# A change to a kernel

A Trainium2 kernel in raw Bass. Each change is traced through the code before it is run; then its result is given, and at the end why.

## The inputs

From the reference program:

~~~python
D_MODEL = 1024
BATCH = 1
SEQ = 512
DEPTH = 4
DEC_BATCH = 8
DEC_SEQ = 1
PAST_LEN = 256
PAGE_SIZE = 128
N_MIXERS = 3
POOL_WINDOWS = (2, 4, 8, 16)
N_POOL_GROUPS = len(POOL_WINDOWS)
POOL_GROUP = D_MODEL // N_POOL_GROUPS
POOL_HIST = max(POOL_WINDOWS) - 1
CONV_WIDTH = 31
CONV_HIST = CONV_WIDTH - 1
N_HEADS = 8
HEAD_DIM = D_MODEL // N_HEADS
QK_DIM = HEAD_DIM // 2
D_FF = -(-8 * D_MODEL // (3 * 256)) * 256
QBLOCK = 128
NORM_EPS = 1e-6
MASK_VALUE = -1e30
N_POOL_LAYERS = len(range(0, DEPTH, N_MIXERS))
N_CONV_LAYERS = len(range(1, DEPTH, N_MIXERS))
N_ATTN_LAYERS = len(range(2, DEPTH, N_MIXERS))
kernel_name = "pool_conv_diffattn_hybrid_step"
~~~

The reference program's inputs, by name, type and shape:

~~~text
x_prompt: float32 [1, 512, 1024]
x_sample: float32 [8, 1, 1024]
state_pool: float32 [2, 8, 15, 1024]
state_conv: float32 [1, 8, 30, 1024]
cache_k: float32 [1, 20, 128, 8, 2, 64]
cache_v: float32 [1, 20, 128, 8, 128]
page_table: int32 [8, 2]
norm_mix: float32 [4, 1024]
norm_ffn: float32 [4, 1024]
pool_w: float32 [2, 4, 256, 256]
pool_scale: float32 [2, 1024]
conv_w_in: float32 [1, 1024, 2048]
conv_b_in: float32 [1, 2048]
conv_dw: float32 [1, 31, 1024]
conv_dw_b: float32 [1, 1024]
conv_ln_g: float32 [1, 1024]
conv_ln_b: float32 [1, 1024]
conv_w_out: float32 [1, 1024, 1024]
conv_b_out: float32 [1, 1024]
attn_w_qkv: float32 [1, 1024, 3072]
attn_q_norm: float32 [1, 64]
attn_k_norm: float32 [1, 64]
attn_lq1: float32 [1, 64]
attn_lk1: float32 [1, 64]
attn_lq2: float32 [1, 64]
attn_lk2: float32 [1, 64]
attn_subln: float32 [1, 128]
attn_w_o: float32 [1, 1024, 1024]
ffn_w_gate: float32 [4, 1024, 2816]
ffn_w_up: float32 [4, 1024, 2816]
ffn_w_down: float32 [4, 2816, 1024]
~~~

## The kernel

This version passes the check below. Parts that the changes do not touch are left out, as marked.

~~~python
import math
from contextlib import ExitStack
import numpy as np
import concourse.bass as bass
from concourse import mybir
F32 = mybir.dt.float32
F32R = mybir.dt.float32r
I32 = mybir.dt.int32
ALU = mybir.AluOpType
ACT = mybir.ActivationFunctionType
AX = mybir.AxisListType
P = 128
D = 1024
KT = D // P
SEQ, DEC = 512, 8
T = SEQ + DEC
# ... lines 17 to 19 left out
HEADS, QK = 8, 64
PAST, PAGE = 256, 128
WINDOWS = (2, 4, 8, 16)
HIST_P, HIST_C, TAPS = 15, 30, 31
EPS = 1e-6
LAMBDA_INIT = 0.8 - 0.6 * math.exp(-0.3 * 2)
SCALE = QK ** -0.5
# ... lines 27 to 31 left out
UNIT, TILE = {}, {}
_u = _m = 0
for _name, _units, _tiles in ORDER:
    UNIT[_name], TILE[_name] = _u, _m
    _u, _m = _u + _units, _m + _tiles
UNITS = _u
V_MIX, V_FFN, V_PSCALE, V_BIN, V_DWB, V_LNG, V_LNB, V_BOUT, V_DW, V_QN, V_KN, V_SUB = (
    0, 32, 64, 80, 96, 104, 112, 120, 128, 376, 377, 378)
C_ID, C_BLK, C_DIST, C_POS, C_CNT = 0, 128, 256, 768, 1024
N_CONST = C_CNT + 64
class At:
    def __init__(self, start, step=0, i=None):
        self.start, self.step, self.i = start, step, i
# ... lines 45 to 57 left out
def tile_of(t, m):
    if m.i is None:
        return t[:, m.start, :]
    return t[:, bass.ds(m.v, 1), :].rearrange("p o c -> p (o c)")
XIN = {1: 0, 2: 1, 3: 2, 4: 3, 5: 4, 7: 5}
# ... lines 63 to 68 stand in the diff
    c[:, C_ID:C_ID + P] = np.eye(P)
    c[0:QK, C_BLK:C_BLK + QK] = 1.0 / QK
    c[QK:P, C_BLK + QK:C_BLK + P] = 1.0 / QK
# ... lines 72 to 78 left out
def trunk_step(nc, x_prompt, x_sample, state_pool, state_conv, cache_k, cache_v, page_table,
# ... lines 80 to 86 left out
    with ctx:
        place = [16512]
        def fixed(name, shape, dt=F32):
# ... lines 90 to 92 left out
        def overlay(start):
            at = [start]
            def take(name, shape, dt=F32):
                t = nc.alloc_sbuf_tensor_at(name, shape, dt, offset=at[0])
                at[0] += (4 * int(np.prod(shape[1:])) + 31) // 32 * 32
                take.end = at[0]
                return t
            return take
        x = fixed("x", [P, KT, T])
# ... lines 102 to 107 stand in the diff
        sq = fixed("sq", [P, 2, T])
        raw = fixed("raw", [P, 4, 1024])
# ... lines 110 to 112 left out
        vec = fixed("vec", [P, 379])
# ... lines 114 to 116 left out
        sub_gain = fixed("sub_gain", [P, 1])
        stage = fixed("stage", [TAIL_C, D])
        qs, ks, vs = (fixed(n, [P, HEADS, DEC]) for n in ("qs", "ks", "vs"))
        temps_at = place[0]
        take = overlay(temps_at)
# ... lines 122 to 126 left out
        take = overlay(arena_at)
# ... lines 128 to 131 left out
        ident = const[:, C_ID:C_ID + P]
        blk = const[:, C_BLK:C_BLK + P]
        take = overlay(arena_at)
# ... lines 135 to 139 left out
        take = overlay(arena_at)
        mix_hi = take("mix_hi", [P, KT, T], F32R)
        mix_lo = take("mix_lo", [P, KT, T], F32R)
        mixer_at = take.end
        take = overlay(mixer_at)
# ... lines 145 to 151 left out
        assert take.end <= arena_end
        take = overlay(mixer_at)
        glu = take("glu", [P, KT, HIST_C + T])
# ... lines 155 to 163 stand in the diff
        q_raw, k_raw, v_raw, qn, kn, ln_q, ln_k = (
            take(n, [P, T]) for n in ("q_raw", "k_raw", "v_raw", "qn", "kn", "ln_q", "ln_k"))
# ... lines 166 to 173 stand in the diff
        t_buf = take("t_buf", [P, SEQ])
        aT = take("aT", [P, SEQ])
# ... lines 176 to 179 left out
        small_at = take.end
# ... lines 181 to 183 left out
        row_inv = take("row_inv", [P, 2, 2])
        o_max = take("o_max", [P, 4, HEADS])
        o_inv = take("o_inv", [P, 4, HEADS])
        o_ss = take("o_ss", [P, 4, HEADS])
# ... lines 188 to 206 stand in the diff
        a_dec = nc.alloc_sbuf_tensor_at("a_dec", [R, PAST + 1], F32, offset=xin_at)
        t_dec = nc.alloc_sbuf_tensor_at("t_dec", [R, PAST + 1], F32, offset=xin_at + 1056)
        aT_dec = nc.alloc_sbuf_tensor_at("aT_dec", [P, 2, R], F32, offset=xin_at + 2112)
# ... lines 210 to 215 stand in the diff
        bank6 = nc.alloc_psum_tensor("bank6", [P, 512], F32)
        bank7 = nc.alloc_psum_tensor("bank7", [P, 512], F32)
        bank = [bank6, bank7]
        def sem(name):
            return ctx.enter_context(nc.semaphore(name))
        landed = [sem(f"landed{s}") for s in range(4)]
        split_hi, split_lo = sem("split_hi"), sem("split_lo")
        units_done = sem("units_done")
        tile_done = sem("tile_done")
        evacuated = sem("evacuated")
# ... lines 226 to 228 left out
        tp_full, tp_taken = sem("tp_full"), sem("tp_taken")
        sg_ready, h_ready, h_hi_ok, h_lo_ok = sem("sg_ready"), sem("h_ready"), sem("h_hi_ok"), sem("h_lo_ok")
        const_in, rows_in, lam_in, hist_in = sem("const_in"), sem("rows_in"), sem("lam_in"), sem("hist_in")
        ready0 = sem("ready0")
# ... lines 233 to 239 stand in the diff
        qkn_ready, t_ready, t_taken = sem("qkn_ready"), sem("t_ready"), sem("t_taken")
        qk_ready, s_taken, max_ready, exp_done, a_ready, at_ready, at_taken, pv_done = (
            sem(n) for n in ("qk_ready", "s_taken", "max_ready", "exp_done", "a_ready", "at_ready", "at_taken", "pv_done"))
# ... lines 243 to 252 stand in the diff
        rows_s_full, rows_s_taken, os_col_ok, os_full, os_in_ok, os_sq_ok, os_scaled, os_back = (
            sem(n) for n in ("rows_s_full", "rows_s_taken", "os_col_ok", "os_full", "os_in_ok", "os_sq_ok",
                             "os_scaled", "os_back"))
        roots_in, roots_ok, o_scaled, o_back, lam_sums, lam_exps = (
            sem(n) for n in ("roots_in", "roots_ok", "o_scaled", "o_back", "lam_sums", "lam_exps"))
# ... lines 258 to 265 left out
        def _(sp):
# ... lines 267 to 318 left out
            for i in range(KT):
                for half in range(2):
                    load(At(UNIT["conv_in"] + 2 * i + half), tiles(conv_w_in[0], 0, KT, slice(half * D + i * P, half * D + (i + 1) * P)))
                if i == 0:
                    sp.wait_ge(units_done, UNIT["conv_in"])
                    for t in range(2):
                        sp.dma_start(chist_rows[:, t, :], state_conv[0, 4 * t:4 * t + 4].rearrange("b j d -> (b j) d")).then_inc(hist_in, 16)
# ... lines 326 to 358 stand in the diff
            load_pool(1)
            sp.wait_ge(units_done, UNIT["pool1"])
            sp.dma_start(hist_rows[:], state_pool[1].rearrange("b j d -> (b j) d")).then_inc(hist_in, 16)
# ... lines 362 to 365 left out
        def _(pe):
# ... lines 367 to 461 left out
            def conv_mixer():
                u, m0 = UNIT["conv_in"], TILE["conv_in"]
                for i in range(KT):
# ... lines 465 to 470 left out
                    if i == 1:
                        pe.wait_ge(hist_in, 48)
                        for b in range(4):
                            batch(TP["conv"] + b, [(240 * k + 120 * t, chist_rows[:, t, (2 * b + k) * P:(2 * b + k + 1) * P])
                                                   for k in range(2) for t in range(2)])
                pe.wait_ge(glu_ready, KT)
# ... lines 477 to 487 stand in the diff
                    pe.wait_ge(csq, k + 1)
                    for h in range(2):
                        last = pe.matmul(pair[:, h, 0:HALF], avg[:], glu[:, k, h * HALF:(h + 1) * HALF],
# ... lines 491 to 497 left out
            def attention():
# ... lines 499 to 541 left out
                def mix_values(g, piece):
# ... lines 543 to 546 left out
                    for off, i in PIECES[piece]:
                        for j in range(i + 1):
# ... lines 549 to 554 stand in the diff
                    if h == 0:
                        first_unit(At(u), At(m0), 4, XIN[4])
                    elif h < HEADS:
# ... lines 558 to 566 left out
                    for j in (1, 2):
# ... lines 568 to 572 left out
                            stats(2 * h + j - 1)
# ... lines 574 to 604 stand in the diff
                pe.wait_ge(new_prod_ok, 1)
# ... lines 606 to 637 stand in the diff
            pe.wait_ge(ready0, 2)
            pe.wait_ge(const_in, 16 * N_CONST_LOADS)
            for t, n in enumerate((P, P, 123)):
# ... lines 641 to 654 left out
        def _(act):
            seq = [0]
            def step(ins):
                seq[0] += 1
                ins.then_inc(act_seq, 1)
                act.wait_ge(act_seq, seq[0])
# ... lines 661 to 735 left out
                        down(i)
# ... lines 737 to 745 stand in the diff
                        act.wait_ge(glu_ready, i - 1)
                    act.activation(gate_s[:, i % 2, :], act_in[:, 1, :], ACT.Sigmoid,
                                   bias=vec[:, V_BIN + KT + i:V_BIN + KT + i + 1]).then_inc(gate_ready, 1)
                    if i == 1:
# ... lines 750 to 758 stand in the diff
                act.wait_ge(cvar, 1)
                step(act.activation(halves(lnb[:]), pair[:, :, 0:HALF], ACT.Ln, bias=eps[:]))
                act.activation(sq[:, 0, :], lnb[:], ACT.Exp, scale=-0.5).then_inc(crstd, 1)
                for k in range(KT):
                    act.wait_ge(cnorm, k + 1)
                    act.activation(conv[:, k, :], glu[:, k, 0:T], ACT.Silu, scale=vec[:, V_LNG + k:V_LNG + k + 1],
                                   bias=vec[:, V_LNB + k:V_LNB + k + 1]).then_inc(cact, 1)
# ... lines 766 to 770 left out
            def attention():
# ... lines 772 to 797 left out
                for h in range(HEADS + 2):
# ... lines 799 to 832 left out
                    if h < HEADS:
# ... lines 834 to 848 stand in the diff
                                         accum_out=m_dec[:, 4 + c:5 + c])
                ins.then_inc(dec_exp_ok, 1)
                act.wait_ge(a_dec_full, 1)
                act.activation(aT_dec[:].rearrange("p j r -> p (j r)"), bank6[:, 0:2 * R], ACT.Copy).then_inc(aT_dec_ok, 1)
# ... lines 853 to 866 stand in the diff
            split(At(0))
            split(At(1))
            for t, n in enumerate((P, P, 123)):
# ... lines 870 to 886 left out
        def _(dve):
            seq = [0]
            def step(ins):
                seq[0] += 1
                ins.then_inc(dve_seq, 1)
                dve.wait_ge(dve_seq, seq[0])
# ... lines 893 to 1004 left out
            def conv_mixer():
# ... lines 1006 to 1030 stand in the diff
                    dve.wait_ge(gate_ready, i + 1)
# ... lines 1032 to 1053 stand in the diff
                    dve.scalar_tensor_tensor(halves(x[:, i, :]), accumulator(At(i)), vec[:, V_BOUT + i:V_BOUT + i + 1],
                                             halves(x[:, i, :]), ALU.add, ALU.add).then_inc(evacuated, 1)
                    split(At(u + i + 2))
                    next_low(XIN[3], At(i), V_FFN + 8)
            def attention():
# ... lines 1059 to 1071 left out
                def maxima(g, piece):
# ... lines 1073 to 1076 left out
                    for off, i in PIECES[piece]:
                        for c in range(2):
                            w, j = (i + 1) * P, i % 2
                            last = dve.tensor_tensor_reduce(
                                out=s_buf[:, c, off:off + w], in0=pair[:, c, off:off + w], in1=bias_h[:, g % 2, SEQ - w:SEQ],
                                scale=1.0, scalar=-3e38, op0=ALU.add, op1=ALU.max, accum_out=row_scl[:, c, j:j + 1])
# ... lines 1083 to 1113 left out
                for h in range(HEADS + 2):
# ... lines 1115 to 1130 left out
                    if h < HEADS:
                        for j, (src, ln, gain, dst) in enumerate(((q_raw, ln_q, V_QN, qn), (k_raw, ln_k, V_KN, kn))):
                            dve.wait_ge(nrm_exp, 2 * h + j + 1)
                            if h:
                                dve.wait_ge(saved_s, 3 * h)
                            dve.scalar_tensor_tensor(dst[:], src[:], vec[:, gain:gain + 1], ln[:], ALU.mult, ALU.mult)\
# ... lines 1137 to 1154 stand in the diff
                step(dve.tensor_scalar(s_dec[:, :, PAST], pair[0:R, 1, 0:2], float(QK), None, ALU.mult))
                step(dve.tensor_reduce(m_dec[:, 0:2], s_dec[:], AX.X, ALU.max))
                dve.tensor_scalar(m_dec[:, 2:4], m_dec[:, 0:2], -SCALE, None, ALU.mult).then_inc(dec_max_ok, 1)
# ... lines 1158 to 1164 left out
                dve.wait_ge(vpage_used, DEC)
                dve.tensor_tensor(os_col[:], pair[:, 0, 0:R], new_dec[:], ALU.add).then_inc(os_col_ok, 1)
                dve.wait_ge(os_full, 1)
                step(dve.tensor_reduce(m_dec[:, 11:12], pair[0:R, 1, 0:P], AX.X, ALU.max, apply_absolute_value=True))
# ... lines 1169 to 1209 stand in the diff
                    dve.tensor_tensor(halves(x[:, i, :]), accumulator(At(i)), halves(x[:, i, :]), ALU.add).then_inc(evacuated, 1)
# ... lines 1211 to 1215 left out
            for j in range(2):
                dve.tensor_tensor_reduce(out=lam_tmp[:, 0:QK], in0=lam_rows[:, 2 * j, :], in1=lam_rows[:, 2 * j + 1, :],
                                         scale=1.0, scalar=0.0, op0=ALU.mult, op1=ALU.add,
# ... lines 1219 to 1234 left out
        def _(pool_e):
# ... lines 1236 to 1252 left out
            for q in range(2):
                store_stage(TP[f"pool{q}"] + 4, HIST_P, pool_state_p[q, 0], pool_state_s[q, :, HIST_P - 1, :])
                add_squares(6 * q + 1)
# ... lines 1256 to 1261 stand in the diff
                k_out = k_rows_p[0, 0].rearrange("(b p) h c d -> p b h (c d)", p=P)
                v_out = v_rows_p[0, 0].rearrange("(b p) h d -> p b h d", p=P)
                pool_e.wait_ge(units_done, UNIT["qkv"])
                for h in range(HEADS + 1):
                    if h < HEADS:
# ... lines 1267 to 1273 left out
                        pool_e.tensor_copy(qs[:, h, :], qn[:, SEQ:T]).then_inc(saved_s, 1)
                        pool_e.tensor_copy(ks[:, h, :], kn[:, SEQ:T]).then_inc(saved_s, 1)
                    if h:
                        g = h - 1
# ... lines 1278 to 1283 stand in the diff
                          .then_inc(stored, 16)
                    pool_e.dma_start(v_rows_s[0, :, 0, h, :], vs_rows_sb[h * DEC:(h + 1) * DEC, :]).then_inc(stored, 16)
# ... lines 1286 to 1315 left out
    for name, shape in OUTPUTS:
# ... lines 1317 to 1320 left out
~~~

## The check

Each version is built for the chip and then run in the instruction-level simulator with its race detector on. The run must end, and the outputs must be finite and agree with the reference within bounds. A version can fail by a data race, a semaphore race, a deadlock, NaN or inf, wrong values, a read of memory that it has not written, or a refusal by the build. The simulator fills memory that was never written with NaN and refuses most reads of bytes that still belong to an earlier tile. The race detector takes semaphore waits and drains, with what follows from them, as order. Queue order serves between TensorE's matmuls and transposes, except in the row-tile case below; on another engine it does not order a compute instruction's write after an earlier compute instruction's read, whatever the distance. It also counts as data races, when nothing orders them, two engines on one PSUM bank and 32-partition quadrant, reads included; two matmuls from different row tiles of one tiling mode into one bank and quadrant; and two Pool instructions in which different Q7 cores both read or both write the same 16 partitions, the cores being counted from each operand's start partition. A wait on an engine's compute instruction covers its earlier compute instructions. Most reads of SBUF or PSUM bytes last written under another tensor's name are refused, padding included.

## Change 1, to the kernel above

~~~diff
--- before.py
+++ after.py
@@ -63,6 +63,7 @@
 PIECES = (((0, 0), (P, 1)), ((0, 2),), ((0, 3),))
 MIX = {"pool0": 0, "conv": 4, "attn": 12, "pool1": 21}
 N_CONST_LOADS = 1 + 10 + 5
+DVE_TILES, POOL_TILES, PE_TILE = (1, 3, 5, 7), (0, 2, 4), 6
 STORED = {"pool0": 2, "conv": 4, "attn": 4 + 2 * HEADS, "pool1": 6 + 2 * HEADS, "end": 6 + 2 * HEADS + 2 * KT}
 def constants():
     c = np.zeros((P, N_CONST), np.float32)
@@ -102,6 +103,7 @@
         xin_at = place[0]
         xin_hi = fixed("xin_hi", [P, KT, T], F32R)
         xin_lo = fixed("xin_lo", [P, KT, T], F32R)
+        rstd_at = place[0]
         rstd = fixed("rstd", [P, T])
         lnb = fixed("lnb", [P, T])
         sqacc = fixed("sqacc", [P, T])
@@ -155,9 +157,12 @@
         conv = take("conv", [P, KT, T])
         hist_c = take("hist_c", [P, KT, DEC, TAPS])
         chist_rows = take("chist_rows", [4 * HIST_C, 2, D])
+        prod_p = take("prod_p", [P, 3, SEQ])
         assert take.end <= arena_end
         x_out = nc.alloc_sbuf_tensor_at("x_out", [P, 4, T], F32, offset=temps_at)
-        prod_s = nc.alloc_sbuf_tensor_at("prod_s", [P, DEC, TAPS], F32, offset=temps_at + 5 * 4 * T)
+        prod_s = nc.alloc_sbuf_tensor_at("prod_s", [P, KT // 2, DEC, TAPS], F32, offset=temps_at + 5 * 4 * T)
+        assert KT // 2 * DEC * TAPS <= 2 * T
+        diag = nc.alloc_sbuf_tensor_at("diag", [P, 4, P], F32, offset=temps_at + 4 * 4 * T)
         act_in = g_buf
         gate_s = sg_buf
         take = overlay(temps_at)
@@ -166,8 +171,7 @@
         assert take.end <= arena_at
         take = overlay(mixer_at)
         o_tok = take("o_tok", [P, 4, HEADS, P])
-        k_page0 = take("k_page0", [P, 2, D])
-        v_page0 = take("v_page0", [P, 2, D])
+        v_page = [take(f"v_page{n}", [P, 2, D]) for n in range(2)]
         head_at = take.end
         s_buf = take("s_buf", [P, 2, SEQ])
         a_buf = take("a_buf", [P, SEQ])
@@ -188,19 +192,15 @@
         o_tmp = take("o_tmp", [P, 3, 4 * HEADS])
         assert take.end <= arena_end, take.end - arena_end
         take = overlay(head_at)
-        k_page1 = take("k_page1", [P, 2, D])
-        v_page1 = take("v_page1", [P, 2, D])
-        assert take.end <= small_at
+        v_page += [take(f"v_page{n}", [P, 2, D]) for n in range(2, 4)]
         ks_rows_sb = take("ks_rows_sb", [HEADS * DEC, P])
         vs_rows_sb = take("vs_rows_sb", [HEADS * DEC, P])
         os_tok = take("os_tok", [HEADS * DEC, P])
         os_sq = take("os_sq", [HEADS * DEC, P])
         assert take.end <= small_at, take.end - small_at
-        k_page, v_page = [k_page0, k_page1], [v_page0, v_page1]
         R = HEADS * DEC
         take = overlay(temps_at)
-        kT = take("kT", [P, 2, D])
-        q_diag = take("q_diag", [P, R, 2])
+        k_prod = take("k_prod", [P, 2, 2, D // 2])
         s_cols = take("s_cols", [P, 2, R, 2])
         s_dec = take("s_dec", [R, 2, PAST + 1])
         assert take.end <= temps_at + 7 * 4 * T
@@ -210,6 +210,9 @@
         os_col = nc.alloc_sbuf_tensor_at("os_col", [P, R], F32, offset=xin_at + 2624)
         m_dec = nc.alloc_sbuf_tensor_at("m_dec", [R, 16], F32, offset=xin_at + 2880)
         new_dec = nc.alloc_sbuf_tensor_at("new_dec", [P, R], F32, offset=xin_at + 2944)
+        take = overlay(xin_at + 3520)
+        k_page = [take(f"k_page{n}", [P, 2, D]) for n in range(3)]
+        assert take.end <= rstd_at
         y_sb = nc.alloc_sbuf_tensor_at("y_sb", [P, KT, SEQ + P], F32, offset=xin_at)
         acc = nc.alloc_psum_tensor("acc", [P, 4, 512], F32)
         pair = nc.alloc_psum_tensor("pair", [P, 2, 512], F32)
@@ -233,7 +236,10 @@
         stored, moved = sem("stored"), sem("moved")
         act_seq, dve_seq, pool_seq = sem("act_seq"), sem("dve_seq"), sem("pool_seq")
         hn_ready, diff_ready, mix_hi_ok, mix_lo_ok = sem("hn_ready"), sem("diff_ready"), sem("mix_hi_ok"), sem("mix_lo_ok")
-        glu_ready, gate_ready, conv_ready = sem("glu_ready"), sem("gate_ready"), sem("conv_ready")
+        glu_ready, gate_ready = sem("glu_ready"), sem("gate_ready")
+        conv_dve_ready, conv_pe_ready, conv_s_ready = sem("conv_dve_ready"), sem("conv_pe_ready"), sem("conv_s_ready")
+        prod_ready, prod_added = sem("prod_ready"), sem("prod_added")
+        diag_ready, diag_used = sem("diag_ready"), sem("diag_used")
         cmean, cent, csq, cvar, crstd, cnorm, cact = (
             sem(n) for n in ("cmean", "cent", "csq", "cvar", "crstd", "cnorm", "cact"))
         nsq_ready, nrm_ready, nrm_ln, nrm_exp = sem("nsq_ready"), sem("nrm_ready"), sem("nrm_ln"), sem("nrm_exp")
@@ -243,10 +249,10 @@
         bias_ready, o_taken, osq_done, oss_done, saved_s = (
             sem(n) for n in ("bias_ready", "o_taken", "osq_done", "oss_done", "saved_s"))
         rows_stored = [sem(f"rows_stored{s}") for s in range(2)]
-        kpage_in = [sem(f"kpage_in{s}") for s in range(2)]
-        vpage_in = [sem(f"vpage_in{s}") for s in range(2)]
-        qdiag_ready, kT_full, kT_a, kT_d, page_used, vpage_used = (
-            sem(n) for n in ("qdiag_ready", "kT_full", "kT_a", "kT_d", "page_used", "vpage_used"))
+        kpage_in = [sem(f"kpage_in{s}") for s in range(3)]
+        vpage_in = [sem(f"vpage_in{s}") for s in range(4)]
+        q_all_ready, kpage_used, vpage_used, factors_ok = (
+            sem(n) for n in ("q_all_ready", "kpage_used", "vpage_used", "factors_ok"))
         s_cols_ok, new_prod_ok, s_rows_full, dec_max_ok, dec_exp_ok, a_dec_ok, a_dec_full, aT_dec_ok = (
             sem(n) for n in ("s_cols_ok", "new_prod_ok", "s_rows_full", "dec_max_ok", "dec_exp_ok", "a_dec_ok",
                              "a_dec_full", "aT_dec_ok"))
@@ -326,33 +332,35 @@
             for i in range(KT):
                 load(At(UNIT["conv_out"] + i), tiles(conv_w_out[0], 0, KT, slice(i * P, (i + 1) * P)))
             load_ffn(1)
+            def page(dst, cache, b, landed_sem):
+                for j in range(2):
+                    r = sp.value_load(page_table[b:b + 1, j:j + 1], min_val=0, max_val=cache.shape[1] - 1)
+                    sp.dma_start(dst[:, j, :], cache[0, bass.ds(r, 1)].rearrange("o p h d -> p (o h d)")).then_inc(landed_sem, 16)
             for h in range(HEADS):
                 for j in range(3):
                     load(At(UNIT["qkv"] + 3 * h + j), tiles(attn_w_qkv[0], 0, KT, slice(j * D + h * P, j * D + (h + 1) * P)))
+                if h == 0:
+                    sp.wait_ge(units_done, UNIT["qkv"])
+                    for b in range(2):
+                        page(v_page[b], cache_v, b, vpage_in[b])
             for i in range(4):
                 load(At(UNIT["w_o"] + i), tiles(attn_w_o[0], 0, KT, slice(i * P, (i + 1) * P)))
-            def page(dst, cache, b, s, landed_sem, free=None):
-                for j in range(2):
-                    at_b = page_table[b:b + 1, j:j + 1] if isinstance(b, int) else page_table[bass.ds(b, 1), j:j + 1]
-                    r = sp.value_load(at_b, min_val=0, max_val=cache.shape[1] - 1)
-                    if free is not None and j == 0:
-                        sp.wait_ge(*free)
-                    sp.dma_start(dst[s][:, j, :], cache[0, bass.ds(r, 1)].rearrange("o p h d -> p (o h d)")).then_inc(landed_sem[s], 16)
             ck = cache_k.rearrange("l n p h c d -> l n p h (c d)")
+            sp.wait_ge(units_done, UNIT["w_o"])
+            for b in range(3):
+                page(k_page[b], ck, b, kpage_in[b])
             sp.wait_ge(pv_done, 3 * HEADS)
             sp.wait_ge(oss_done, HEADS)
             for s in range(2):
                 sp.wait_ge(rows_stored[s], 16 * HEADS)
-            for b in range(2):
-                page(k_page, ck, b, b, kpage_in)
-            for b in range(2):
-                page(v_page, cache_v, b, b, vpage_in)
-            with sp.Fori(0, DEC // 2 - 1) as i:
-                for s in range(2):
-                    page(k_page, ck, i * 2 + (s + 2), s, kpage_in, (page_used, i * 2 + (s + 1)))
-            with sp.Fori(0, DEC // 2 - 1) as i:
-                for s in range(2):
-                    page(v_page, cache_v, i * 2 + (s + 2), s, vpage_in, (vpage_used, i * 2 + (s + 1)))
+            for b in range(2, 4):
+                page(v_page[b], cache_v, b, vpage_in[b])
+            for b in range(3, DEC):
+                sp.wait_ge(kpage_used, b - 2)
+                page(k_page[b % 3], ck, b, kpage_in[b % 3])
+            for b in range(4, DEC):
+                sp.wait_ge(vpage_used, b - 3)
+                page(v_page[b % 4], cache_v, b, vpage_in[b % 4])
             for i in range(4, KT):
                 load(At(UNIT["w_o"] + i), tiles(attn_w_o[0], 0, KT, slice(i * P, (i + 1) * P)))
             load_ffn(2)
@@ -477,11 +485,22 @@
                 for b in range(2):
                     tails(TP["conv"] + 4 + b, glu, SEQ, TAIL_C, b)
                 pe.wait_ge(rstd_ready, 3)
-                for k in range(KT):
-                    pe.wait_ge(conv_ready, k + 1)
+                for w in range(TAPS):
+                    pe.wait_ge(diag_ready, w + 1)
+                    last = pe.matmul(pair[:, 0, :], diag[:, w % 4, :], glu[:, PE_TILE, w:w + SEQ],
+                                     start=w == 0, stop=w == TAPS - 1)
+                    last.then_inc(diag_used, 1)
+                pe.wait_ge(conv_s_ready, 2)
+                pe.wait_ge(conv_pe_ready, 1)
+                order = [1, 3, 0, 2, 6, 5, 7, 4]
+                for j, k in enumerate(order):
+                    if k in DVE_TILES:
+                        pe.wait_ge(conv_dve_ready, DVE_TILES.index(k) + 1)
+                    elif k in POOL_TILES:
+                        pe.wait_ge(prod_added, (TAPS - 1) * (POOL_TILES.index(k) + 1))
                     for h in range(2):
                         last = pe.matmul(pair[:, h, 0:HALF], avg[:], conv[:, k, h * HALF:(h + 1) * HALF],
-                                         start=k == 0, stop=k == KT - 1)
+                                         start=j == 0, stop=j == KT - 1)
                 last.then_inc(cmean, 1)
                 pe.wait_ge(cent, KT)
                 for k in range(KT):
@@ -549,6 +568,13 @@
                             last = pe.matmul(bank7[:, i * P:(i + 1) * P], aT[:, off + j * P:off + (j + 1) * P],
                                              v_tok[:, g % 2, j, :], start=j == 0, stop=j == i)
                     last.then_inc(pv_done, 1)
+                def turn_back(h):
+                    pe.wait_ge(o_scaled, h + 1)
+                    if h:
+                        pe.wait_ge(mix_lo_ok, MIX["attn"] + h)
+                    for b in range(4):
+                        last = pe.transpose(bank6[:, b * P:(b + 1) * P], o_tok[:, b, h, :], ident)
+                    last.then_inc(o_back, 1)
                 pe.wait_ge(tp_taken, TP["conv"] + 6)
                 for h in range(HEADS + 2):
                     n = 3 * h
@@ -574,31 +600,23 @@
                         if 1 <= h <= HEADS:
                             mix_values(h - 1, j - 1)
                             scores(h - 1, j)
-                pe.wait_ge(qdiag_ready, 1)
-                pe.wait_ge(s_taken, 3 * HEADS)
-                pe.wait_ge(evacuated, TILE["w_o"])
-                with pe.Fori(0, DEC // 2) as i:
-                    for s in range(2):
-                        pe.wait_ge(kpage_in[s], i * 32 + 32)
-                        for j, to in enumerate((pair, acc)):
-                            for h in range(HEADS):
-                                last = pe.transpose(to[:, h // 4, (h % 4) * P:(h % 4 + 1) * P],
-                                                    k_page[s][:, j, h * P:(h + 1) * P], ident)
-                            last.then_inc(kT_full, 1)
-                        for j in range(2):
-                            pe.wait_ge(kT_a, i * 4 + (2 * s + j + 1))
-                            pe.wait_ge(kT_d, i * 4 + (2 * s + j + 1))
-                            for h in range(HEADS):
-                                last = pe.matmul(bank6[:, bass.ds(i * 4 + (j * R + h * DEC + s) * 2, 2)],
-                                                 kT[:, j, h * P:(h + 1) * P],
-                                                 q_diag[:, bass.ds(i * 2 + (h * DEC + s), 1), :].rearrange("p o c -> p (o c)"),
-                                                 start=True, stop=True)
-                        last.then_inc(page_used, 1)
+                pe.wait_ge(saved_s, 3 * HEADS)
                 pe.wait_ge(o_taken, HEADS)
                 for j, src in enumerate((ks, vs)):
                     last = pe.transpose(bank7[0:R, j * P:(j + 1) * P], src[:].rearrange("p h b -> p (h b)"), ident)
                 last.then_inc(rows_s_full, 1)
-                pe.wait_ge(s_cols_ok, 1)
+                pe.wait_ge(evacuated, TILE["w_o"])
+                for b in range(DEC):
+                    if b >= 2:
+                        pe.wait_ge(kpage_used, b - 1)
+                    for h in range(HEADS):
+                        last = pe.matmul(acc[:, 2 * (b % 2) + h // 4, (h % 4) * P:(h % 4 + 1) * P],
+                                         qs[:, h, b:b + 1].to_broadcast([P, P]), ident, start=True, stop=True)
+                    last.then_inc(q_all_ready, 1)
+                    if b:
+                        turn_back(b - 1)
+                turn_back(HEADS - 1)
+                pe.wait_ge(s_cols_ok, DEC)
                 for c in range(2):
                     for j in range(2):
                         pe.transpose(pair[0:R, 0, (c * 2 + j) * P:(c * 2 + j + 1) * P], s_cols[:, j, :, c], ident)
@@ -606,32 +624,26 @@
                 pe.matmul(pair[0:R, 1, 0:2], new_dec[:], blk[:, 0:P:QK], start=True, stop=True).then_inc(s_rows_full, 1)
                 pe.wait_ge(a_dec_ok, 1)
                 pe.wait_ge(rows_s_taken, 2)
+                pe.wait_ge(mix_lo_ok, MIX["attn"] + HEADS)
                 for j in range(2):
                     pe.transpose(bank6[:, j * R:(j + 1) * R], a_dec[:, j * PAGE:(j + 1) * PAGE], ident[0:R, 0:R])
                 pe.matmul(bank7[:, 0:R], a_dec[:, PAST:PAST + 1].to_broadcast([R, P]), ident[0:R, 0:R],
                           start=True, stop=True).then_inc(a_dec_full, 1)
                 pe.wait_ge(aT_dec_ok, 1)
-                with pe.Fori(0, DEC // 2) as i:
-                    for s in range(2):
+                with pe.Fori(0, DEC // 4) as i:
+                    for s in range(4):
                         pe.wait_ge(vpage_in[s], i * 32 + 32)
                         for h in range(HEADS):
                             for j in range(2):
-                                last = pe.matmul(pair[:, 0, bass.ds(i * 2 + (h * DEC + s), 1)],
+                                last = pe.matmul(pair[:, 0, bass.ds(i * 4 + (h * DEC + s), 1)],
                                                  v_page[s][:, j, h * P:(h + 1) * P],
-                                                 aT_dec[:, j, bass.ds(i * 2 + (h * DEC + s), 1)],
+                                                 aT_dec[:, j, bass.ds(i * 4 + (h * DEC + s), 1)],
                                                  start=j == 0, stop=j == 1)
                         last.then_inc(vpage_used, 1)
                 pe.wait_ge(os_col_ok, 1)
                 pe.transpose(pair[:R, 1, 0:P], os_col[:], ident).then_inc(os_full, 1)
                 pe.wait_ge(os_scaled, 1)
                 pe.transpose(bank7[:, 0:R], os_tok[:], ident[0:R, 0:R]).then_inc(os_back, 1)
-                for h in range(HEADS):
-                    pe.wait_ge(o_scaled, h + 1)
-                    if h:
-                        pe.wait_ge(mix_lo_ok, MIX["attn"] + 1 + h)
-                    for b in range(4):
-                        last = pe.transpose(bank6[:, b * P:(b + 1) * P], o_tok[:, b, h, :], ident)
-                    last.then_inc(o_back, 1)
                 pe.wait_ge(mix_lo_ok, MIX["attn"] + 1 + HEADS)
                 for i in range(KT):
                     unit(At(UNIT["w_o"] + i), At(TILE["w_o"] + i), mix_hi, mix_lo)
@@ -737,9 +749,26 @@
             def conv_mixer():
                 u, m0 = UNIT["conv_in"], TILE["conv_in"]
                 token_scale(2)
+                def tap(w, i):
+                    return vec[:, V_DW + w * KT + i:V_DW + w * KT + i + 1]
+                def products(f0, f1):
+                    for f in range(f0, min(f1, TAPS * len(POOL_TILES))):
+                        t, w = divmod(f, TAPS)
+                        i = POOL_TILES[t]
+                        if w == 0:
+                            act.wait_ge(glu_ready, i + 1)
+                            act.activation(conv[:, i, 0:SEQ], glu[:, i, 0:SEQ], ACT.Identity, scale=tap(0, i),
+                                           bias=vec[:, V_DWB + i:V_DWB + i + 1]).then_inc(prod_ready, 1)
+                        else:
+                            p = (TAPS - 1) * t + w - 1
+                            if p >= 3:
+                                act.wait_ge(prod_added, p - 2)
+                            act.activation(prod_p[:, p % 3, :], glu[:, i, w:w + SEQ], ACT.Copy, scale=tap(w, i)).then_inc(prod_ready, 1)
                 for i in range(KT):
                     n = At(u + 2 * i)
                     split(n + 2)
+                    if i:
+                        products(8 * i - 4, 8 * i)
                     split(n + 3)
                     act.wait_ge(evacuated, m0 + 2 * i + 2)
                     if i >= 2:
@@ -750,9 +779,19 @@
                         for b in range(4):
                             take_batch(TP["conv"] + b, hist_c[:, 2 * b:2 * b + 2, :, 0:HIST_C],
                                        bank[b % 2][:, 0:480].rearrange("p (k b j) -> p k b j", k=2, b=DEC))
+                    products(8 * i, 8 * i + 4)
                 act.wait_ge(stored, 16 * STORED["pool0"])
                 for b in range(2):
                     take_batch(TP["conv"] + 4 + b, stage[0:TAIL_C, 512 * b:512 * b + 512], bank[b % 2][0:TAIL_C, :])
+                for w in range(TAPS):
+                    if w >= 4:
+                        act.wait_ge(diag_used, w - 3)
+                    act.activation(diag[:, w % 4, :], ident, ACT.Copy, scale=tap(w, PE_TILE)).then_inc(diag_ready, 1)
+                    products(8 * KT - 4 + w, 8 * KT - 3 + w)
+                products(8 * KT - 4 + TAPS, TAPS * len(POOL_TILES))
+                act.wait_ge(diag_used, TAPS)
+                act.activation(conv[:, PE_TILE, 0:SEQ], pair[:, 0, :], ACT.Identity,
+                               bias=vec[:, V_DWB + PE_TILE:V_DWB + PE_TILE + 1]).then_inc(conv_pe_ready, 1)
                 for k in range(KT):
                     act.wait_ge(cent, k + 1)
                     act.activation(glu[:, k, 0:T], conv[:, k, :], ACT.Square).then_inc(csq, 1)
@@ -834,15 +873,14 @@
                         norm(2 * h + 1, ln_k)
                     if 1 <= h <= HEADS:
                         exps(g, 2)
-                with act.Fori(0, DEC) as b:
-                    for j, src in enumerate((pair, acc)):
-                        act.wait_ge(kT_full, b * 2 + (j + 1))
-                        act.activation(kT[:, j, 0:512], src[:, 0, :], ACT.Copy).then_inc(kT_a, 1)
-                act.wait_ge(page_used, DEC)
-                act.activation(s_cols[:].rearrange("p j r c -> p (j r c)"), bank6[:, 0:4 * R], ACT.Copy).then_inc(s_cols_ok, 1)
                 act.wait_ge(rows_s_full, 1)
                 act.activation(ks_rows_sb[:], bank7[0:R, 0:P], ACT.Copy).then_inc(rows_s_taken, 1)
                 act.activation(vs_rows_sb[:], bank7[0:R, P:2 * P], ACT.Copy).then_inc(rows_s_taken, 1)
+                act.wait_ge(roots_in, 1)
+                act.activation(o_tmp[:, 0:2, :], o_tmp[:, 0:2, :], ACT.Sqrt).then_inc(roots_ok, 1)
+                for h in range(HEADS):
+                    act.wait_ge(o_back, h + 1)
+                    act.activation(mix_hi[:, h, 0:SEQ], bank6[:, :], ACT.Copy, scale=sub_gain[:]).then_inc(mix_hi_ok, 1)
                 act.wait_ge(dec_max_ok, 1)
                 for c in range(2):
                     ins = act.activation(s_dec[:, c, :], s_dec[:, c, :], ACT.Exp, bias=m_dec[:, 2 + c:3 + c], scale=SCALE,
@@ -853,14 +891,10 @@
                 act.wait_ge(os_in_ok, 1)
                 act.activation(os_sq[:], os_tok[:], ACT.Square, accum_out=m_dec[:, 8:9]).then_inc(os_sq_ok, 1)
                 act.wait_ge(roots_in, 2)
-                act.activation(m_dec[:, 9:11], m_dec[:, 9:11], ACT.Sqrt)
-                act.activation(o_tmp[:, 0:2, :], o_tmp[:, 0:2, :], ACT.Sqrt).then_inc(roots_ok, 1)
+                act.activation(m_dec[:, 9:11], m_dec[:, 9:11], ACT.Sqrt).then_inc(roots_ok, 1)
                 act.wait_ge(os_back, 1)
                 act.activation(mix_hi[:, :, SEQ:T], bank7[:, 0:R].rearrange("p (h b) -> p h b", h=HEADS), ACT.Copy,
                                scale=sub_gain[:]).then_inc(mix_hi_ok, 1)
-                for h in range(HEADS):
-                    act.wait_ge(o_back, h + 1)
-                    act.activation(mix_hi[:, h, 0:SEQ], bank6[:, :], ACT.Copy, scale=sub_gain[:]).then_inc(mix_hi_ok, 1)
                 for i in range(KT):
                     split(At(UNIT["w_o"] + i + 2))
                     updated(5, TILE["w_o"], At(i), i, V_FFN + 16)
@@ -1006,25 +1040,38 @@
                 u, m0 = UNIT["conv_in"], TILE["conv_in"]
                 dve.wait_ge(rstd_ready, 3)
                 step(dve.memset(glu[:, :, 0:HIST_C], 0.0))
-                def taps(i):
-                    def tap(w):
-                        return vec[:, V_DW + w * KT + i:V_DW + w * KT + i + 1]
-                    out = conv[:, i, 0:SEQ]
-                    step(dve.tensor_scalar(out, glu[:, i, 0:SEQ], tap(0), vec[:, V_DWB + i:V_DWB + i + 1], ALU.mult, ALU.add))
-                    for w in range(1, TAPS):
-                        step(dve.scalar_tensor_tensor(out, glu[:, i, w:w + SEQ], tap(w), out, ALU.mult, ALU.add))
-                def sample(i):
-                    step(dve.tensor_copy(hist_c[:, i, :, HIST_C], glu[:, i, HIST_C + SEQ:HIST_C + T]))
-                    w = vec[:, V_DW + i:V_DW + (TAPS - 1) * KT + i + 1:KT].unsqueeze(1).to_broadcast([P, DEC, TAPS])
-                    step(dve.tensor_tensor(prod_s[:], hist_c[:, i], w, ALU.mult))
-                    step(dve.tensor_reduce(conv[:, i, SEQ:T], prod_s[:], AX.X, ALU.add))
-                    dve.tensor_scalar(conv[:, i, SEQ:T], conv[:, i, SEQ:T], vec[:, V_DWB + i:V_DWB + i + 1], None, ALU.add)\
-                       .then_inc(conv_ready, 1)
+                def taps(f0, f1):
+                    for f in range(f0, f1):
+                        t, w = divmod(f, TAPS)
+                        i = DVE_TILES[t]
+                        tap = vec[:, V_DW + w * KT + i:V_DW + w * KT + i + 1]
+                        out = conv[:, i, 0:SEQ]
+                        if w == 0:
+                            ins = dve.tensor_scalar(out, glu[:, i, 0:SEQ], tap, vec[:, V_DWB + i:V_DWB + i + 1], ALU.mult, ALU.add)
+                        else:
+                            ins = dve.scalar_tensor_tensor(out, glu[:, i, w:w + SEQ], tap, out, ALU.mult, ALU.add)
+                        if w < TAPS - 1:
+                            step(ins)
+                        else:
+                            ins.then_inc(conv_dve_ready, 1)
+                def samples(half):
+                    k = slice(4 * half, 4 * half + 4)
+                    step(dve.tensor_copy(hist_c[:, k, :, HIST_C], glu[:, k, HIST_C + SEQ:HIST_C + T]))
+                    w = vec[:, V_DW:V_DW + TAPS * KT].rearrange("p (w k) -> p k w", k=KT)[:, k].unsqueeze(2)\
+                        .to_broadcast([P, KT // 2, DEC, TAPS])
+                    step(dve.tensor_tensor(prod_s[:], hist_c[:, k], w, ALU.mult))
+                    step(dve.tensor_reduce(conv[:, k, SEQ:T], prod_s[:], AX.X, ALU.add))
+                    b = vec[:, V_DWB + 4 * half:V_DWB + 4 * half + 4].unsqueeze(2).to_broadcast([P, KT // 2, DEC])
+                    dve.tensor_tensor(conv[:, k, SEQ:T], conv[:, k, SEQ:T], b, ALU.add).then_inc(conv_s_ready, 1)
                 for i in range(KT):
                     n = At(u + 2 * i)
                     dve.wait_ge(units_done, (n + 1).v)
+                    if i:
+                        dve.wait_ge(glu_ready, i)
                     dve.tensor_tensor(halves(act_in[:, 0, :]), accumulator(At(0)), halves(rstd[:]), ALU.mult).then_inc(evacuated, 1)
                     split(n + 2)
+                    if i >= 2:
+                        taps(10 * i - 15, 10 * i - 10)
                     dve.wait_ge(units_done, (n + 2).v)
                     dve.tensor_tensor(halves(act_in[:, 1, :]), accumulator(At(1)), halves(rstd[:]), ALU.mult).then_inc(evacuated, 1)
                     split(n + 3)
@@ -1032,22 +1079,28 @@
                     dve.wait_ge(evacuated, m0 + 2 * i + 1)
                     dve.scalar_tensor_tensor(glu[:, i, HIST_C:HIST_C + T], act_in[:, 0, :], vec[:, V_BIN + i:V_BIN + i + 1],
                                              gate_s[:, i % 2, :], ALU.add, ALU.mult).then_inc(glu_ready, 1)
-                    dve.wait_ge(glu_ready, i + 1)
-                    taps(i)
-                    if i >= 3:
+                    if i >= 1:
+                        if i == 1 or 10 * i - 10 == TAPS:
+                            dve.wait_ge(glu_ready, i + 1)
+                        taps(10 * i - 10, 10 * i - 5)
+                    if i == 3:
                         dve.wait_ge(tp_taken, TP["conv"] + 4)
-                        for k in range(0 if i == 3 else i, i + 1):
-                            sample(k)
+                        dve.wait_ge(glu_ready, 4)
+                        samples(0)
+                dve.wait_ge(glu_ready, KT)
+                samples(1)
+                taps(10 * KT - 15, TAPS * len(DVE_TILES))
                 dve.wait_ge(cmean, 1)
                 for k in range(KT):
-                    dve.wait_ge(conv_ready, k + 1)
                     dve.tensor_tensor(halves(conv[:, k, :]), halves(conv[:, k, :]), pair[:, :, 0:HALF], ALU.subtract).then_inc(cent, 1)
                 dve.wait_ge(crstd, 1)
-                for k in range(KT):
-                    dve.tensor_tensor(glu[:, k, 0:T], conv[:, k, :], sq[:, 0, :], ALU.mult).then_inc(cnorm, 1)
-                for k in range(KT):
-                    dve.wait_ge(mix_hi_ok, MIX["conv"] + k + 1)
-                    dve.tensor_tensor(mix_lo[:, k, :], conv[:, k, :], mix_hi[:, k, :].bitcast(F32), ALU.subtract).then_inc(mix_lo_ok, 1)
+                for j in range(KT + 2):
+                    if j < KT:
+                        dve.tensor_tensor(glu[:, j, 0:T], conv[:, j, :], sq[:, 0, :], ALU.mult).then_inc(cnorm, 1)
+                    if j >= 2:
+                        k = j - 2
+                        dve.wait_ge(mix_hi_ok, MIX["conv"] + k + 1)
+                        dve.tensor_tensor(mix_lo[:, k, :], conv[:, k, :], mix_hi[:, k, :].bitcast(F32), ALU.subtract).then_inc(mix_lo_ok, 1)
                 u = UNIT["conv_out"]
                 for i in range(KT):
                     dve.wait_ge(units_done, u + i + 1)
@@ -1137,18 +1190,47 @@
                                .then_inc(qkn_ready, 1)
                     if 1 <= h <= HEADS:
                         weights(h - 1, 2)
+                def radicands(mean_out, sum_out, ss, inv):
+                    step(dve.tensor_tensor(mean_out, inv, inv, ALU.mult))
+                    step(dve.tensor_scalar(mean_out, mean_out, EPS, None, ALU.mult))
+                    step(dve.scalar_tensor_tensor(mean_out, ss, 1.0 / P, mean_out, ALU.mult, ALU.add))
+                    step(dve.tensor_copy(sum_out, ss))
+                def factors(out, mean_root, sum_root, largest):
+                    step(dve.scalar_tensor_tensor(sum_root, largest, 2.0 ** -64, sum_root, ALU.mult, ALU.mult))
+                    step(dve.tensor_scalar(sum_root, sum_root, 1.0, None, ALU.is_lt))
+                    step(dve.reciprocal(out, mean_root))
+                    step(dve.tensor_tensor(out, out, sum_root, ALU.mult))
+                flat = "p b h -> p (b h)"
+                dve.wait_ge(oss_done, HEADS)
+                radicands(o_tmp[:, 0, :], o_tmp[:, 1, :], o_ss[:].rearrange(flat), o_inv[:].rearrange(flat))
+                dve.memset(row_inv[:, 0, 0:1], 0.0).then_inc(roots_in, 1)
                 dve.wait_ge(saved_s, 3 * HEADS)
-                step(dve.memset(q_diag[:], 0.0))
-                for c in range(2):
-                    rows = slice(c * QK, (c + 1) * QK)
-                    last = dve.tensor_copy(q_diag[rows, :, c], qs[rows].rearrange("p h b -> p (h b)"))
-                last.then_inc(qdiag_ready, 1)
                 dve.tensor_tensor(new_dec[:], qs[:].rearrange("p h b -> p (h b)"), ks[:].rearrange("p h b -> p (h b)"), ALU.mult)\
                    .then_inc(new_prod_ok, 1)
-                with dve.Fori(0, DEC) as b:
-                    for j, src in enumerate((pair, acc)):
-                        dve.wait_ge(kT_full, b * 2 + (j + 1))
-                        dve.tensor_copy(kT[:, j, 512:1024], src[:, 1, :]).then_inc(kT_d, 1)
+                def head_low(h):
+                    dve.wait_ge(mix_hi_ok, MIX["attn"] + 1 + h)
+                    dve.scalar_tensor_tensor(mix_lo[:, h, 0:SEQ], bank6[:, :], sub_gain[:], mix_hi[:, h, 0:SEQ].bitcast(F32),
+                                             ALU.mult, ALU.subtract).then_inc(mix_lo_ok, 1)
+                for b in range(DEC):
+                    dve.wait_ge(q_all_ready, b + 1)
+                    dve.wait_ge(kpage_in[b % 3], 32 * (b // 3 + 1))
+                    if b:
+                        dve.wait_ge(s_cols_ok, b)
+                    q_all = acc[:, 2 * (b % 2):2 * (b % 2) + 2, :].unsqueeze(1).to_broadcast([P, 2, 2, D // 2])
+                    dve.tensor_tensor(k_prod[:], k_page[b % 3][:].rearrange("p j (t c) -> p j t c", t=2), q_all, ALU.mult)\
+                       .then_inc(kpage_used, 1)
+                    if b == 0:
+                        dve.wait_ge(roots_ok, 1)
+                        factors(o_tmp[:, 2, :], o_tmp[:, 0, :], o_tmp[:, 1, :], o_max[:].rearrange(flat))
+                        dve.memset(row_inv[:, 0, 0:1], 0.0).then_inc(factors_ok, 1)
+                    dve.wait_ge(kpage_used, b + 1)
+                    dve.tensor_reduce(s_cols[:].rearrange("p j (h b) c -> p (j h) b c", b=DEC)[:, :, b, :],
+                                      k_prod[:].rearrange("p j t (g c d) -> p (j t g) c d", c=2, d=QK), AX.X, ALU.add)\
+                       .then_inc(s_cols_ok, 1)
+                    if b >= 2:
+                        head_low(b - 2)
+                head_low(HEADS - 2)
+                head_low(HEADS - 1)
                 dve.wait_ge(s_rows_full, 1)
                 dve.tensor_tensor(s_dec[:, :, 0:PAST], pair[0:R, 0, :].rearrange("p (c k) -> p c k", c=2),
                                   const[0:R, C_POS:C_POS + PAST].unsqueeze(1).to_broadcast([R, 2, PAST]), ALU.add)
@@ -1169,41 +1251,15 @@
                 step(dve.tensor_scalar(m_dec[:, 11:12], m_dec[:, 11:12], 1e-15, 1e37, ALU.max, ALU.min))
                 step(dve.reciprocal(m_dec[:, 12:13], m_dec[:, 11:12]))
                 dve.tensor_scalar(os_tok[:], pair[0:R, 1, 0:P], m_dec[:, 12:13], None, ALU.mult).then_inc(os_in_ok, 1)
-                def radicands(mean_out, sum_out, ss, inv):
-                    step(dve.tensor_tensor(mean_out, inv, inv, ALU.mult))
-                    step(dve.tensor_scalar(mean_out, mean_out, EPS, None, ALU.mult))
-                    step(dve.scalar_tensor_tensor(mean_out, ss, 1.0 / P, mean_out, ALU.mult, ALU.add))
-                    step(dve.tensor_copy(sum_out, ss))
-                def factors(out, mean_root, sum_root, largest):
-                    step(dve.scalar_tensor_tensor(sum_root, largest, 2.0 ** -64, sum_root, ALU.mult, ALU.mult))
-                    step(dve.tensor_scalar(sum_root, sum_root, 1.0, None, ALU.is_lt))
-                    step(dve.reciprocal(out, mean_root))
-                    step(dve.tensor_tensor(out, out, sum_root, ALU.mult))
-                flat = "p b h -> p (b h)"
-                dve.wait_ge(oss_done, HEADS)
-                radicands(o_tmp[:, 0, :], o_tmp[:, 1, :], o_ss[:].rearrange(flat), o_inv[:].rearrange(flat))
-                dve.memset(row_inv[:, 0, 0:1], 0.0).then_inc(roots_in, 1)
                 dve.wait_ge(os_sq_ok, 1)
                 radicands(m_dec[:, 9:10], m_dec[:, 10:11], m_dec[:, 8:9], m_dec[:, 12:13])
                 dve.memset(row_inv[:, 0, 0:1], 0.0).then_inc(roots_in, 1)
-                dve.wait_ge(roots_ok, 1)
+                dve.wait_ge(roots_ok, 2)
                 factors(m_dec[:, 13:14], m_dec[:, 9:10], m_dec[:, 10:11], m_dec[:, 11:12])
                 dve.tensor_scalar(os_tok[:], os_tok[:], m_dec[:, 13:14], None, ALU.mult).then_inc(os_scaled, 1)
-                factors(o_tmp[:, 2, :], o_tmp[:, 0, :], o_tmp[:, 1, :], o_max[:].rearrange(flat))
-                scale = o_tmp[:, 2, :].rearrange("p (b h) -> p b h", b=4)
-                def scale_head(h):
-                    dve.tensor_tensor(o_tok[:, :, h, :], o_tok[:, :, h, :], scale[:, :, h:h + 1].to_broadcast([P, 4, P]), ALU.mult)\
-                       .then_inc(o_scaled, 1)
-                scale_head(0)
-                dve.wait_ge(mix_hi_ok, MIX["attn"] + 1)
+                dve.wait_ge(mix_hi_ok, MIX["attn"] + HEADS + 1)
                 dve.scalar_tensor_tensor(mix_lo[:, :, SEQ:T], bank7[:, 0:R].rearrange("p (h b) -> p h b", h=HEADS), sub_gain[:],
                                          mix_hi[:, :, SEQ:T].bitcast(F32), ALU.mult, ALU.subtract).then_inc(mix_lo_ok, 1)
-                for h in range(HEADS):
-                    if h + 1 < HEADS:
-                        scale_head(h + 1)
-                    dve.wait_ge(mix_hi_ok, MIX["attn"] + 2 + h)
-                    dve.scalar_tensor_tensor(mix_lo[:, h, 0:SEQ], bank6[:, :], sub_gain[:], mix_hi[:, h, 0:SEQ].bitcast(F32),
-                                             ALU.mult, ALU.subtract).then_inc(mix_lo_ok, 1)
                 u = UNIT["w_o"]
                 for i in range(KT):
                     dve.wait_ge(units_done, u + i + 1)
@@ -1256,6 +1312,14 @@
                 if q:
                     break
                 add_squares(2)
+                for t, i in enumerate(POOL_TILES):
+                    out = conv[:, i, 0:SEQ]
+                    for w in range(1, TAPS):
+                        p = (TAPS - 1) * t + w - 1
+                        pool_e.wait_ge(prod_ready, TAPS * t + w + 1)
+                        if w > 1:
+                            pool_e.wait_ge(prod_added, p)
+                        pool_e.tensor_tensor(out, out, prod_p[:, p % 3, :], ALU.add).then_inc(prod_added, 1)
                 store_stage(TP["conv"] + 6, HIST_C, conv_state_p[0, 0], conv_state_s[0, :, HIST_C - 1, :])
                 add_squares(3)
                 add_squares(4)
@@ -1278,6 +1342,11 @@
                         pool_e.wait_ge(t_taken, 2 * g + 2)
                         pool_e.dma_start(k_out[:, :, g, :], k_tok[:, g % 2]).then_inc(rows_stored[g % 2], 16)
                         pool_e.dma_start(v_out[:, :, g, :], v_tok[:, g % 2]).then_inc(rows_stored[g % 2], 16)
+                pool_e.wait_ge(factors_ok, 1)
+                scale = o_tmp[:, 2, :].rearrange("p (b h) -> p b h", b=4)
+                for h in range(HEADS):
+                    pool_e.tensor_tensor(o_tok[:, :, h, :], o_tok[:, :, h, :], scale[:, :, h:h + 1].to_broadcast([P, 4, P]), ALU.mult)\
+                          .then_inc(o_scaled, 1)
                 pool_e.wait_ge(rows_s_taken, 2)
                 for h in range(HEADS):
                     pool_e.dma_start(k_rows_s[0, :, 0, h].rearrange("b c d -> b (c d)"), ks_rows_sb[h * DEC:(h + 1) * DEC, :])\
~~~

### Trace

1. Hunks in order.
- Constants: `DVE_TILES`, `POOL_TILES`, `PE_TILE`.
- SBUF: `rstd_at`, `prod_p`, a larger `prod_s`, and `diag`. There are four `v_page` tiles (two at `head_at`), `k_prod` replaces `kT`/`q_diag`, and three `k_page` tiles sit in the xin area.
- Semaphores: `conv_*_ready`, `prod_*`, `diag_*`, `kpage_*`, `q_all_ready`, `factors_ok`.
- SP: early V and K pages, then unrolled refills.
- PE: diagonal taps into `pair` bank 0, reordered mean, q broadcasts into `acc`, `turn_back` in bank6, and rows into bank7 earlier.
- ACT: tap products, diagonals, earlier `ks_rows_sb`/`vs_rows_sb`, earlier roots and heads.
- DVE: flattened taps, batched samples, K products, `head_low`.
- Pool: tap additions and head scaling.

2. New conv space. `diag` is 4*128*4 = 2048 B in a 2080 B gap. `prod_s` is 4*8*31*4 = 3968 B, below 4160. `prod_p` adds 6144 B; the mixer overlay becomes 17600+16640+7936+8192+6144 = 56512 B. `arena_end` is left out, so the total cannot be formed.

3. Do the DVE taps read a tile before it is written? At i=1 the wait is `glu_ready` 2 and f=0..4 uses tile 1. At i=4 the slices are 25..29 and 30..34; f=31 enters tile 3, and `dve.wait_ge(glu_ready, i)` has already passed 4. At i=7, f=62 enters tile 5 with `glu_ready` 7 passed. The tail 65..123 follows `glu_ready` 8. The slices are contiguous, and each accumulation inside a tile is stepped. Closed.

4. Product ring. Product p writes slot p%3 after `prod_added >= p-2`, so addition p-3 is complete. Pool waits for `prod_ready >= 31t+w+1`, exactly f+1, and for its previous addition when w>1. Tile 2 starts at f=31, issued in `products(28, 32)` at i=4, needing `glu_ready` 3. Tile 4 starts at f=62 after the input loop. ACT, Pool and DVE form no cycle here.

5. PE taps. `diag` slot w%4 is rewritten only after `diag_used >= w-3`. All 31 matmuls share one group of 512 columns, one bank. ACT evacuates after `diag_used` 31, and the mean matmul waits for `conv_pe_ready`. The mean covers each of 8 tiles once and waits for its owner; both sample halves are covered by `conv_s_ready` 2. The mean's completion also orders DVE's unguarded `cent` reads.

6. The DVE tail waits for `mix_hi_ok` for k=0 at j=2, when only three `cnorm` increments exist. Could ACT be stuck waiting for the fourth? That depends on whether `mix_hi` is written inside ACT's SiLU loop. The deciding lines 766 to 770 are left out, so this stays open and no deadlock is claimed.

7. K pages. They occupy xin+3520 to xin+28096, inside 33280 B and above the end of `new_dec` at 3200. SP waits for `units_done` up to `w_o`, so qkv reads of xin are complete. Refill b waits for `kpage_used` b-2: b=3 needs 1, b=5 needs 3, b=7 needs 5, each meaning product b-3 finished. DVE's thresholds are 32, 64 and 96 by b//3. Closed.

8. V pages. Pages 0 and 1 load after all units preceding qkv, where conv and FFN arena readers are complete. Pages 2 and 3 at `head_at` wait for `pv_done`, `oss_done` and both `rows_stored`. Refill 4 waits for `vpage_used` 1, and refill 7 waits for 4. PE's two trips of four wait for 32 and then 64. Closed.

9. Scores. The broadcast matmul gives column n = q[n] on every partition. For b=0 it fills `acc` banks 0,1; for b=1 banks 2,3; b=2 waits for `kpage_used` 1. DVE takes one PSUM input, legal by the Trainium skill's PSUM page. The reduction has 16 x 2 x 64 inputs and 16 x 2 outputs, matching (j h), c. `k_prod` reuse waits for `s_cols_ok` b. Closed.

10. Head return. PE does q0, q1, `turn_back(0)`, q2, `turn_back(1)`. `turn_back(1)` waits for `mix_lo_ok` base+1, from `head_low(0)`, which follows DVE product 2; q2 is already issued. `turn_back(0)` needs Pool's scaling, which needs `factors_ok` from DVE's b=0. No cycle. Final bank6 reuse waits for base+8; bank7's sample result uses base+9. Values and order close.

11. Removed ACT waits. The old copy into `ks_rows_sb` came after `act.wait_ge(page_used, DEC)`. That wait followed page loads, which followed SP's `sp.wait_ge(rows_stored[s], 16 * HEADS)`. Now ACT has only `act.wait_ge(rows_s_full, 1)`, and PE before it has `saved_s` 24 and `o_taken` 8. Does either cover Pool's output DMAs?
For h=7 Pool raises `saved_s` to 24; the DMAs `v_out[:, :, g, :], v_tok[:, g % 2]` for g=7 are issued at h=8. `o_taken` concerns attention output taken from PSUM. Neither waits for `rows_stored`. The DMA page says only the full completion count proves a DMA finished; issuing it proves nothing.

12. Do the bytes meet? `ks_rows_sb` starts two 8192 B pages past `head_at`, at 16384, and `vs_rows_sb` ends at 17408. From `head_at`, `s_buf` takes 4096, `a_buf` 2048, `t_buf` 2048 and `aT` 2048, ending at 10240. The next four declarations are left out. `k_tok` and `v_tok`, by their uses [P, 2, 4, 128], take 4096 each, and `bias_h`, [P, 2, 512], another 4096. If those two token buffers come first, the second covers 14336 to 18432 and its slot 1, used by g=7, is exactly 16384 to 18432. With `bias_h` first, the first token buffer occupies that range. A 2048 B buffer ahead moves slot 0, used by g=6, there; that DMA is also unwaited at the end. Only an arrangement such as `bias_h` between them avoids it. The overlap is therefore inferred, though most layouts produce it.

13. Is there another path from those DMAs to ACT? The only printed full-count wait is SP's. It now gates V pages 2 and 3, read by PE after `aT_dec_ok`, later than ACT's copies. ACT's early copies write partitions 0:64 while a token-row DMA may still be reading them. Reuse waits inside the left-out head loop could cover earlier occupants, while g=6 and g=7 have no successor in their slots.

14. Weighing. Conv taps, page rings and bank6 turns close on their counts. The riskiest access is ACT's write of `ks_rows_sb`, whose path through `page_used` to `rows_stored` was removed. The forecast is a data race between that copy and the last `k_tok`/`v_tok` output DMA. Uncertainty remains over the left-out layout and the lines of step 6.

Verdict before the run: it fails with a data race (chance of passing: 27 in 100).

### Result

The version failed with a data race.

~~~text
RaceCondition: Single-core race (core 0)
WRITE(ks_rows_sb_127) without proper synchronization with prior op READ(k_tok_114) that updates rows_stored1 to 112, but this WRITE only waited on rows_stored1 >= 96. The prior op is SDMA packets on SWDGE queue 0 (qPoolDynamic) engines 0,1,2,3,4,5,6,7,8,9,10,11,12,13,14,15 (#18 on engine 0).
Prior Instruction I-15132 :  PL DMACopy wait:S[t_taken]>=16 out=[dt.float32@out_k_rows_p_set+896:[[1024, 128], [131072, 4], [1, 128]]] in=[dt.float32@k_tok_114_set+512:[[1024, 128], [128, 4], [1, 128]]] queue=qPoolDynamic mode=Copy oob_is_err=True cce_op=AluOpType.bypass single_packet=False ant_dge_precooked=False  update:S[rows_stored1]+=16
Current Instruction I-11652 : ACT Activation wait:S[rows_s_full]>=1 out=[dt.float32@ks_rows_sb_127_set:[[128, 64], [1, 128]]] in=[dt.float32@bank7_set:[[512, 64], [1, 128]], 0, 1, 0] func=ActivationFunctionType.Copy  update:S[rows_s_taken]++1
~~~

## Trying a fix

Step 11 found this fault, and the message settles step 12's layout: `ks_rows_sb` meets `k_tok` slot 1. The g=7 key DMA takes `rows_stored1` to 112, but ACT has only 96. ACT needs `16 * HEADS`, 128, on both semaphores, which also covers `v_tok` and `vs_rows_sb`.

~~~diff
--- before.py
+++ after.py
@@ -875,4 +875,6 @@
                         exps(g, 2)
                 act.wait_ge(rows_s_full, 1)
+                for s in range(2):
+                    act.wait_ge(rows_stored[s], 16 * HEADS)
                 act.activation(ks_rows_sb[:], bank7[0:R, 0:P], ACT.Copy).then_inc(rows_s_taken, 1)
                 act.activation(vs_rows_sb[:], bank7[0:R, P:2 * P], ACT.Copy).then_inc(rows_s_taken, 1)
~~~

Each slot serves four heads with two DMAs of 16, so 128 is its final count and both copies then follow every token-row read. Pool issues the last pair before waiting for `factors_ok` or `rows_s_taken`, so no cycle arises. SP's waits already guard V pages 2 and 3. The remaining risk is a later race around the early roots, `turn_back` or page tiles, which the first fault may have hidden; left-out lines keep that open. Chance of passing: 76 in 100.

The patched version passed the check.

The run confirms that the added waits cure the race in the simulator; the patched version was not run on a chip. The patch gives up the overlap of ACT's two row copies, and of its later work, with the last row DMAs. The message shows a conflict on slot 1 alone, so the wait on `rows_stored[0]` may be more order than needed, and no run tested it alone. No other printed place needs the same mend.

## Why change 1 failed

The deciding rule is the DMA page's in the Trainium skill: only the full completion count shows that a DMA is done. Before the change, `act.wait_ge(page_used, DEC)` led through PE's page waits to SP's full wait on both semaphores. A chip could also be harmed: ACT can overwrite bytes the DMA has not yet read, putting wrong rows into the K output (not run).

The trace in hindsight. The forecast was right, by the right cause. Steps 11 and 12 decided it and hold; step 12's overlap rested on left-out declarations, and the message bears it out. Step 13 supposed left-out reuse waits that cover earlier occupants; the count that ACT was ordered after fits that, since it covers g=1, 3 and 5. Step 6 left open a stall at `mix_hi_ok`, resting on left-out ACT lines; the patched version keeps that DVE loop and ran to its end, so the stall does not occur in the simulator. Step 2's arena total also rested on an unprinted limit, and the build accepted it.

To carry over. When a change drops an engine's wait or moves a write earlier into overlaid SBUF, follow the dropped wait back to every DMA completion it implied, and check that the write still comes after the full count of the last DMAs that read the old tile, by a wait on the writing engine or through a chain of waits on other engines.
